# A change to a kernel

A Trainium2 kernel in raw Bass. Each change is traced through the code before it is run; then its result is given, and at the end why.

## The inputs

From the reference program:

~~~python
D_MODEL = 1024
BATCH = 1
SEQ = 1024
DEPTH = 2
DEC_BATCH = 8
DEC_SEQ = 8
PAST_LEN = 2048
PAGE_SIZE = 128
N_EVEN = (DEPTH + 1) // 2
N_ODD = DEPTH // 2
HEAD_DIM = 64
NSA_HEADS = 8
NSA_KV_HEADS = 2
NSA_GROUP = NSA_HEADS // NSA_KV_HEADS
CMP_BLOCK = 64
SEL_BLOCK = CMP_BLOCK
CMP_HIDDEN = 64
SEL_TOPK = 16
NSA_WINDOW = 512
SEL_FORCE = 1.0e4
SSM_HEADS = 8
SSM_HEAD_DIM = 64
SSM_D_INNER = SSM_HEADS * SSM_HEAD_DIM
SSM_GROUPS = 2
SSM_STATE = 128
SSM_CONV = 4
SSM_CHUNK = 128
SSM_CONV_DIM = SSM_D_INNER + 2 * SSM_GROUPS * SSM_STATE
SWA_HEADS = 16
SWA_KV_HEADS = 2
SWA_GROUP = SWA_HEADS // SWA_KV_HEADS
SWA_WINDOW = 128
FFN_HIDDEN = -(-8 * D_MODEL // (3 * 256)) * 256
Q_BLK = 128
RMS_EPS = 1e-6
NSA_WIDTH = NSA_HEADS * HEAD_DIM
NSA_KV_WIDTH = 2 * NSA_KV_HEADS * HEAD_DIM
EVEN_SPLITS = (NSA_WIDTH, NSA_KV_WIDTH, NSA_KV_WIDTH, NSA_KV_WIDTH, 3 * NSA_HEADS, SSM_D_INNER, SSM_CONV_DIM, SSM_HEADS)
EVEN_PROJ = sum(EVEN_SPLITS)
F32 = jnp.float32
~~~

The reference program's inputs, by name, type and shape:

~~~text
x_prompt: float32 [1, 1024, 1024]
x_sample: float32 [8, 8, 1024]
cache_nsa_cmp_kv: float32 [1, 160, 128, 2, 2, 64]
cache_nsa_slc_kv: float32 [1, 160, 128, 2, 2, 64]
state_nsa_win_kv: float32 [1, 8, 512, 2, 2, 64]
state_ssm: float32 [1, 8, 8, 64, 128]
state_ssm_conv: float32 [1, 8, 3, 1024]
state_swa_kv: float32 [1, 8, 128, 2, 2, 64]
page_table: int32 [8, 16]
norm_mix: float32 [2, 1024]
norm_ffn: float32 [2, 1024]
norm_final: float32 [1024]
w_in_even: float32 [1, 1024, 2848]
w_out_even: float32 [1, 1024, 1024]
cmp_pe_k: float32 [1, 64, 64]
cmp_w1_k: float32 [1, 64, 64, 64]
cmp_w2_k: float32 [1, 64, 64]
cmp_pe_v: float32 [1, 64, 64]
cmp_w1_v: float32 [1, 64, 64, 64]
cmp_w2_v: float32 [1, 64, 64]
ssm_conv_w: float32 [1, 4, 1024]
ssm_conv_b: float32 [1, 1024]
ssm_dt_bias: float32 [1, 8]
ssm_a_log: float32 [1, 8]
ssm_d: float32 [1, 8]
ssm_norm: float32 [1, 512]
w_in_odd: float32 [1, 1024, 1280]
w_out_odd: float32 [1, 1024, 1024]
swa_sinks: float32 [1, 16]
w_gate_up: float32 [2, 1024, 5632]
w_down: float32 [2, 2816, 1024]
~~~

## The kernel

This version passes the check below. Parts that the changes do not touch are left out, as marked.

~~~python
from contextlib import ExitStack
import numpy as np
import concourse.bass as bass
from concourse import mybir
F32 = mybir.dt.float32
F32R = mybir.dt.float32r
I32 = mybir.dt.int32
ALU = mybir.AluOpType
ACT = mybir.ActivationFunctionType
AX_X = mybir.AxisListType.X
P = 128
HALF = 64
D_MODEL = 1024
KC = D_MODEL // P
SEQ = 1024
NB = 8
DL = 8
TS = NB * DL
T = SEQ + TS
# ... lines 20 to 23 left out
NPAGE = PAST // PAGE
ALLPAGES = NB * NPAGE
HD = 64
# ... lines 27 to 29 left out
BLK = 64
NCB = PAST // BLK
PCB = SEQ // BLK
# ... lines 33 to 63 left out
XPAD = CONV - 1
XS0 = XPAD + SEQ
# ... lines 66 to 72 stand in the diff
def constants():
    f = np.float32
# ... lines 75 to 86 left out
    tc = np.arange(PT)[None, :, None] * P + p[:, None, None] - ((np.arange(PCB) + 1) * BLK - 1)[None, None]
# ... lines 88 to 93 left out
    c["dec_off"] = sl[:, None] * np.arange(BLK)[None]
    c["dec_blk"] = -sl[:, None] * (PAST + t[:, None] - BLK * np.arange(NCB)[None])
    dw = WIN0 + t[:, None] - np.arange(WIN0)[None]
    c["dec_win"] = np.where(dw <= WIN0, -sl[:, None] * dw, NEG)
    c["dec_cmp"] = -sl[:, None] * (PAST + t[:, None] - ((np.arange(NCB) + 1) * BLK - 1)[None])
    j = np.arange(TS)
    bp = np.arange(NB // 2)
# ... lines 101 to 142 left out
        self.engine, self.sem, self.n = engine, sem, 0
# ... lines 144 to 147 left out
def build(nc, d, const):
    ctx = ExitStack()
    with ctx:
# ... lines 151 to 153 left out
        def sem(name):
            if name not in sems:
                sems[name] = ctx.enter_context(nc.semaphore(name))
            return sems[name]
# ... lines 158 to 173 left out
        arena = sb("arena", [P, ARENA])
# ... lines 175 to 184 left out
        xT = at(x0, KC, T)
# ... lines 186 to 225 left out
        ps = ctx.enter_context(nc.psum_tensor("ps", [P, 8, 512], F32))
        stage_end = sem("stage_end")
# ... lines 228 to 231 left out
        unit_free = [sem("unit_free0"), sem("unit_free1")]
# ... lines 233 to 264 left out
        dense = []
# ... lines 266 to 299 left out
        DENSE0 = len(dense)
# ... lines 301 to 313 left out
        class Engine:
# ... lines 315 to 319 left out
            def end_stage(self, name):
                assert STAGES[self.stage] == name, name
                self.stage += 1
                self.ns.drain().then_inc(stage_end, 1)
                self.e.wait_ge(stage_end, 4 * self.stage)
# ... lines 325 to 335 left out
            def unit_start(self, s):
                if self.seen[s]:
                    self.e.wait_ge(unit_free[s], self.seen[s])
# ... lines 339 to 341 left out
            def unit_wait(self, s):
                self.seen[s] += 1
                self.e.wait_ge(unit_ready[s], self.seen[s])
# ... lines 345 to 348 left out
        BATCH = ((0, 80), (80, ALLPAGES))
# ... lines 350 to 376 left out
        dt_bias, a_exp = cst[:, 696:704], cst[:, 704:712]
# ... lines 378 to 413 left out
        def load(e, name, after=None):
            if after:
                e.wait_ge(stage_end, END[after])
# ... lines 417 to 454 left out
        class Pieces:
# ... lines 456 to 460 left out
            def one(self):
# ... lines 462 to 464 left out
                before = [o for o in range(p) if piece_bank(o) == piece_bank(p)]
# ... lines 466 to 482 left out
        class Evict:
            def __init__(self, e, act):
                self.e, self.act, self.n = e, act, 0
            def __call__(self, count=1):
                for _ in range(count):
# ... lines 488 to 493 left out
                    copy = nc.scalar.copy if self.act else nc.vector.tensor_copy
# ... lines 495 to 498 left out
                    if kind == "kv":
# ... lines 500 to 503 left out
                        copy(dst, src[0:n, 0:WCOL]).then_inc(done, 1)
                    elif kind == "q":
                        nc.scalar.mul(qT[:, u, a:b], src, HD ** -0.5).then_inc(done, 1)
                    elif kind == "z":
                        copy(zT[:, u, a:b], src).then_inc(done, 1)
                    elif b > SEQ:
                        copy(xbc[:, u, XPAD + a:XPAD + SEQ], src[:, 0:SEQ - a])
                        copy(tail[:, u, :, XPAD:], src[:, SEQ - a:].rearrange("p (b t) -> p b t", b=NB)).then_inc(done, 1)
                    else:
                        copy(xbc[:, u, XPAD + a:XPAD + b], src).then_inc(done, 1)
# ... lines 514 to 617 left out
        def values_pe(pe, batch):
            first, last = BATCH[batch]
# ... lines 620 to 624 left out
        def front_dve(dve, E):
# ... lines 626 to 629 left out
            def setup():
                loaded(dve, "setup_in")
                v.tensor_copy(sinkx.rearrange("p (h t) -> p h t", t=DL),
                              row40[0:1, 0:16].unsqueeze(2).to_broadcast([1, 16, DL])).then_inc(sem("front_dve"), 1)
# ... lines 634 to 890 left out
        def page_loads(e, pool_view, slot, first, count, semaphore):
# ... lines 892 to 938 left out
        def ssm_pe(pe, E, piece):
            def before(c):
# ... lines 941 to 1119 left out
        def scores_max_dve(dve, E):
# ... lines 1121 to 1125 left out
            v.tensor_tensor(s3, s3, cm.unsqueeze(2).to_broadcast([P, 64, PCB]), ALU.subtract).then_inc(sem("front_dve"), 1)
        def scores_p_dve(dve, E):
# ... lines 1128 to 1137 left out
            v.tensor_tensor(s3, s3, cden.unsqueeze(2).to_broadcast([P, 64, PCB]), ALU.mult).then_inc(sem("front_dve"), 1)
        def ssm_act(act, E, evict):
# ... lines 1140 to 1155 left out
            for b in range(NB):
# ... lines 1157 to 1159 left out
                nc.scalar.copy(s0t, ps[:, 4 * (1 - b % 2)]).then_inc(sem("s0t_ready"), 1)
# ... lines 1161 to 1340 left out
        def attn_dve(dve, E):
# ... lines 1342 to 1346 left out
            step_wait(dve, "pe", "turned")
# ... lines 1348 to 1416 left out
        def attn_act(act, E):
            act.wait_ge(sem("kt_tr"), 2)
            nc.scalar.copy(kW, ps[:, 3:6].rearrange("p b c -> p (b c)")[:, 0:T]).then_inc(sem("kt_w"), 1)
# ... lines 1420 to 1429 left out
            def base(ri):
                r, i, _ = UNITS[2 * ri]
                act.wait_ge(sem("at_cmp"), ri + 1)
                nc.scalar.copy(oN[:, r, toks(i)], ps[:, 6 + ri % 2, 256:384]).then_inc(sem("at_base"), 1)
            def factors(ri):
# ... lines 1435 to 1437 left out
                nc.scalar.copy(fac[ri % 2], ps[:, 6 + ri % 2, 2 * P:4 * P]).then_inc(sem("at_fac"), 1)
# ... lines 1439 to 1452 left out
        SEQ_AT = (0, 18944, 34328, 42096, 4096)
# ... lines 1454 to 1475 left out
        dec_off, pick = at(24128, 1, BLK)[:, 0], at(24192, 1, 24)[:, 0]
        pair_own, grow = at(24216, 1, 4)[:, 0], at(24220, NB // 2, 3)
        pc, selb = at(24232, NB // 2, NCB), at(24360, NB // 2, NCB + 1)
# ... lines 1479 to 1483 left out
        ds, dw = at(46192, NCB + 1, BLK), at(b0, 1, WIN0 + TS)[:, 0]
# ... lines 1485 to 1488 left out
        loads["dec_in"] = [(dec_cmp, const["dec_cmp"]), (dec_blk, const["dec_blk"]), (dec_off, const["dec_off"]),
# ... lines 1490 to 1492 left out
        last_bias = at(SEQ_AT[2] + P, NPAGE, 256)[:, :, 0:P]
# ... lines 1494 to 1496 left out
        NPAIR = NB // 2
        def key_groups(p, chunks):
            return [("k", b, j) for j in chunks for b in (2 * p, 2 * p + 1)]
        dgroups = key_groups(0, [0])
        for p in range(NPAIR):
            dgroups += key_groups(p, range(1, 5))
            if p == 0:
                dgroups += key_groups(1, [0])
            else:
                if p >= 2:
                    dgroups.append(("o", p - 2, 0))
# ... lines 1508 to 1514 stand in the diff
            return "dve" if kind == "p" and j % 2 == 0 else "act"
        def group_copied(e, k):
            name = copied_by(dgroups[k][0], dgroups[k][2])
            e.wait_ge(sem(f"dt_cp_{name}"), sum(copied_by(o[0], o[2]) == name for o in dgroups[:k + 1]))
        def dec_sp(sp):
            step_wait(sp, "pe", "turned")
# ... lines 1521 to 1533 left out
            turned(sp, 1)
            dec_pages(sp, 5, pages[2])
            pages = page_numbers(sp, mybir.EngineType.SP, 6)
            turned(sp, 3)
            dec_pages(sp, 6, pages)
            sp.wait_ge(sem("dt_pv"), 2)
            turned(sp, 6)
# ... lines 1541 to 1549 left out
        def dec_pool(pool, E):
            pool.wait_ge(sem("dt_c"), 1)
            for b in range(2, NB):
                if b == 5:
                    pages = page_numbers(pool, mybir.EngineType.Pool, 7)
                if b in (5, 6):
                    turned(pool, 2 * b - 9)
                if b == 7:
                    pool.wait_ge(sem("dt_pv"), 1)
                    dec_pages(pool, 7, pages)
                window_load(pool, b)
            pool.wait_ge(sem("dt_pv"), 3)
            pool.wait_ge(sem("dt_cp_dve"), sum(copied_by(o[0], o[2]) == "dve" for o in dgroups))
        def dec_pe(pe, E):
            loaded(pe, "dec_in")
            pe.wait_ge(sem("q_rows"), 1)
            for b in range(NB):
                part = slice(b % 2 * HD, (b % 2 + 1) * HD)
                nc.tensor.matmul(ps[part, 0, b // 2 * NCB:(b // 2 + 1) * NCB], qbd[:, b], kcT[:, b * NCB:(b + 1) * NCB],
# ... lines 1569 to 1575 left out
            def group(kind, b, j):
                k = done[0]
                assert dgroups[k] == (kind, b, j)
# ... lines 1579 to 1595 left out
            def score_pair(p, j):
                pair = [(b, slice(b % 2 * HD, (b % 2 + 1) * HD)) for b in (2 * p, 2 * p + 1)]
                group_copied(pe, dgroups.index(("k", 2 * p + 1, j)))
                for h in range(2):
                    for b, part in pair:
                        mm = nc.tensor.matmul(ps[part, j, h * 256:(h + 1) * 256], qbd[:, b],
                                              kt[b % 2][:, 4 * j + 2 * h:4 * j + 2 * h + 2].rearrange("p a b -> p (a b)"),
                                              start=True, stop=True)
                if j == 4:
                    for k in range(2):
                        for b, part in pair:
                            mm = nc.tensor.matmul(ps[part, 5, k * TS:(k + 1) * TS], qbd[:, b], knew[:, k], start=True, stop=True)
                mm.then_inc(sem("dt_qk"), 1)
# ... lines 1609 to 1614 stand in the diff
                            src = ds[:, 8 * j + 2 * i:8 * j + 2 * i + 2].rearrange("p a b -> p (a b)") if j < 4 \
                                else dw[:, i * P:(i + 1) * P]
# ... lines 1617 to 1624 left out
                if bp:
                    pe.wait_ge(sem("dt_ob"), bp)
# ... lines 1627 to 1635 left out
                if bp + 2 < NPAIR:
# ... lines 1637 to 1644 left out
                mm.then_inc(sem("dt_pv"), 1)
            def turn_out(bp):
                pe.wait_ge(sem("dt_ob"), bp + 1)
                bank = group("o", bp, 0)
                nc.tensor.transpose(bank[:, 0:P], ob_dec[bp % 2], ident[:]).then_inc(sem("dt_tr"), 1)
            turn_pair(0, 0)
            for p in range(NPAIR):
                for j in range(5):
                    if j < 4:
                        turn_pair(p, j + 1)
                    elif p == 0:
# ... lines 1656 to 1666 left out
                    if p >= 2 and j == 4:
                        pe.wait_ge(sem("dt_ob"), p - 1)
                    score_pair(p, j)
                    if p == 0 and j == 0:
                        pe.wait_ge(sem("dt_dve"), 3)
                        for bp in range(NPAIR):
                            mm = nc.tensor.matmul(ps[:, 5, 256:256 + NCB], pair_sum[:, 96 - 32 * bp:224 - 32 * bp], pc[:, bp],
                                                  start=bp == 0, stop=bp == NPAIR - 1)
# ... lines 1675 to 1678 left out
                            .then_inc(sem("dt_c"), 1)
                if p >= 2:
# ... lines 1681 to 1689 stand in the diff
                act.wait_ge(sem("dt_tr"), k + 1)
                if p:
                    act.wait_ge(sem("dt_qk"), 5 * (p - 1) + j + 1)
                nc.scalar.copy(kt[b % 2][:, 4 * j:4 * j + 4], ps[:, 6 + k % 2].rearrange("p (a b) -> p a b", a=4))\
                    .then_inc(sem("dt_cp_act"), 1)
        def copy_probs(e, copy, which, bp):
            for j in range(6):
                if copied_by("p", j) != which:
                    continue
                k = dgroups.index(("p", bp, j))
                e.wait_ge(sem("dt_tr"), k + 1)
                if bp:
                    e.wait_ge(sem("dt_pv"), bp)
                b4 = ps[:, 6 + k % 2].rearrange("p (a b) -> p a b", a=4)
                if j < 5:
                    i = copy(pts[:, 4 * j:4 * j + 4], b4)
                else:
                    copy(ptx[:, 0:2], b4[0:TS, 0:2])
                    i = copy(ptx[0:NCB, 2], b4[0:NCB, 2])
                i.then_inc(sem(f"dt_cp_{which}"), 1)
        def dec_act(act, E):
# ... lines 1711 to 1734 left out
            copy_probs(act, nc.scalar.copy, "act", 0)
# ... lines 1736 to 1738 left out
            for p in range(2, NPAIR):
# ... lines 1740 to 1747 left out
                copy_out(act, p - 2)
                copy_probs(act, nc.scalar.copy, "act", p - 1)
# ... lines 1750 to 1757 stand in the diff
            act.wait_ge(sem("dt_tr"), k + 1)
            for b in (2 * bp, 2 * bp + 1):
                for g in range(G):
# ... lines 1761 to 1763 left out
                    i = nc.scalar.copy(oN[half, :, t0:t0 + DL],
                                       ps[half, 6 + k % 2, c:c + 32].rearrange("p (r t) -> p r t", r=R0))
            i.then_inc(sem("dt_cp_act"), 1)
        def dec_dve(dve, E):
# ... lines 1768 to 1777 left out
            ch(v.tensor_tensor(pc, ps[:, 0, 0:P].rearrange("p (b n) -> p b n", b=4),
                               dec_cmp.unsqueeze(1).to_broadcast([P, 4, NCB]), ALU.add))
            ch(v.tensor_reduce(m4, pc, AX_X, ALU.max))
            v.tensor_tensor(gp, ps[:, 1, 0:96].rearrange("p (b n) -> p b n", b=4),
                            pick.unsqueeze(1).to_broadcast([P, 4, 24]), ALU.mult)
            v.tensor_tensor(pc, pc, m4.unsqueeze(2).to_broadcast([P, 4, NCB]), ALU.subtract).then_inc(sem("dt_dve"), 1)
# ... lines 1784 to 1788 left out
            v.tensor_tensor(pc, pc, d4.unsqueeze(2).to_broadcast([P, 4, NCB]), ALU.mult).then_inc(sem("dt_dve"), 1)
            v.memset(selb[:, :, NCB:], 0.0)
            dve.wait_ge(sem("dt_c"), 2)
            v.tensor_copy(imp, ps[:, 5, 256:256 + NCB]).then_inc(sem("dt_dve"), 1)
            v.tensor_tensor(pc, pc, grow[:, :, 0:1].to_broadcast([P, 4, NCB]), ALU.mult)
            dve.wait_ge(sem("dt_dve"), 4)
            def read_chunk(j):
                dve.wait_ge(sem("dt_qk"), j + 1)
                return v.tensor_tensor(ds[:, 8 * j:8 * j + 8], ps[:, j].rearrange("p (a c) -> p a c", c=BLK),
                                       dec_off.unsqueeze(1).to_broadcast([P, 8, BLK]), ALU.add)
# ... lines 1799 to 1806 left out
            v.tensor_tensor(sel_bd, imp.unsqueeze(1).to_broadcast([P, 4, NCB]),
                            pair_own.unsqueeze(2).to_broadcast([P, 4, NCB]), ALU.mult).then_inc(sem("dt_dve"), 1)
# ... lines 1809 to 1813 left out
            def finish(bp):
                o = ob_dec[bp % 2]
                dve.wait_ge(sem("dt_pv"), bp + 1)
                ch(v.tensor_scalar(o, ps[:, 5, P:2 * P], small[:, 4:5], None, ALU.mult))
                ch(v.scalar_tensor_tensor(out=o, in0=ps[:, 5, 2 * P:3 * P], scalar=small[:, 5:6], in1=o, op0=ALU.mult, op1=ALU.add))
                v.tensor_tensor(o, o, ps[:, 5, 3 * P:], ALU.add).then_inc(sem("dt_ob"), 1)
            for bp in range(NB // 2):
# ... lines 1821 to 1832 stand in the diff
                i = v.tensor_tensor(dw[:, WIN0:], ps[:, 5, TS:2 * TS], dec_new[:, bp], ALU.add)
                if bp == 0:
                    ch(i)
                    i = v.tensor_scalar(selb[:, :, 0:NCB], ps[:, 5, 384:512].rearrange("p (b n) -> p b n", b=4), -NEG, NEG,
                                        ALU.mult, ALU.add)
                i.then_inc(sem("dt_read"), 1)
                if bp == NPAIR - 1:
                    dve.wait_ge(sem("dt_read"), 2 * bp + 1)
                    v.tensor_tensor_reduce(ds[:, NCB], ds[:, NCB], selb[:, bp, NCB:].to_broadcast([P, BLK]), -1.0, -NEG,
                                           ALU.add, ALU.min, small[:, 7:8]).then_inc(sem("dt_bias"), 1)
                    dve.wait_ge(sem("dt_bias"), 2)
                    v.tensor_tensor_reduce(ds[:, 0:NCB].rearrange("p (a b) c -> p a (b c)", b=2),
                                           ps[:, 0:4].rearrange("p a (b c) -> p (a b) c", c=2 * BLK), last_bias, -1.0,
                                           small[:, 7:8], ALU.add, ALU.min, small[:, 0:1]).then_inc(sem("dt_m"), 1)
                    v.tensor_tensor(dw[:, 0:WIN0], ps[:, 4], dec_win, ALU.add).then_inc(sem("dt_read"), 1)
                elif bp:
                    v.tensor_tensor(ds[:, 0:NCB], ps[:, 0:4].rearrange("p a (b c) -> p (a b) c", c=BLK),
                                    dec_off.unsqueeze(1).to_broadcast([P, NCB, BLK]), ALU.add)
                    v.tensor_tensor(dw[:, 0:WIN0], ps[:, 4], dec_win, ALU.add).then_inc(sem("dt_read"), 1)
                dve.wait_ge(sem("dt_read"), 2 * bp + 2)
                if bp == 0:
                    ch(v.tensor_tensor(selb[:, :, 0:NCB], selb[:, :, 0:NCB], dec_blk.unsqueeze(1).to_broadcast([P, 4, NCB]),
                                       ALU.add))
                if bp < NPAIR - 1:
                    v.tensor_tensor_reduce(ds, ds, selb[:, bp].unsqueeze(2).to_broadcast([P, NCB + 1, BLK]), -1.0, -NEG,
# ... lines 1858 to 1862 left out
                for j in ((), (0, 1), (2,), (3,))[bp]:
                    v.scalar_tensor_tensor(out=zT[:, j], in0=zT[:, j], in1=rs_flat, scalar=cols[:, gain("ssm") + j:gain("ssm") + j + 1],
# ... lines 1865 to 1870 stand in the diff
                ch(v.tensor_tensor(small[:, 4:6], small[:, 4:6], grow[:, bp, 1:3], ALU.mult))
                copy_probs(dve, v.tensor_copy, "dve", bp)
# ... lines 1873 to 1875 left out
        def split_weights(pool, E, count):
            for _ in range(count):
                n = E.dense
                E.dense += 1
                s = n % WSLOTS
                last = n == len(dense) - 1
                if last:
                    pool.wait_ge(sem("w_end"), 16)
                else:
                    pool.wait_ge(wd_ready[s], wd_count[n])
                raw, lo = w_raw[s], w_lo[s]
                if last:
                    raw, lo = w_raw_end, w_lo_end
                    pool.wait_ge(*dense_done[n - WSLOTS])
                E.chain(nc.gpsimd.tensor_copy(w_hi[s], raw))
                nc.gpsimd.tensor_tensor(lo, raw, w_hi[s].bitcast(F32), ALU.subtract).then_inc(w_split, 1)
        def split_panel(pe, E, cols):
            n = E.dense
            E.dense += 1
            pe.wait_ge(w_split, n + 1)
            lo = w_lo[n % WSLOTS] if n < len(dense) - 1 else w_lo_end
            return [x.rearrange("p (k n) -> p k n", n=cols) for x in (w_hi[n % WSLOTS], lo)]
        def panel_used(E, s):
            dense_done.append((unit_ready[s], E.seen[s]))
        def split_unit(pe, E, s, n, w_of, x_of, before=None):
            E.unit_start(s)
            order = [(kind, k) for k in range(n) for kind in ("hh", "hl", "lh")]
            for m, (kind, k) in enumerate(order):
                if before:
                    before(kind, k)
                (wh, wl), (xh, xl) = w_of(k), x_of(k)
                w, x = {"hh": (wh, xh), "hl": (wh, xl), "lh": (wl, xh)}[kind]
# ... lines 1908 to 1914 stand in the diff
                    if part == 0:
                        E.unit_start(s)
                    for m, (kind, k) in enumerate(order):
                        if s == 0:
                            before(kind, k)
                        (wh, wl), (xh, xl) = w_of(s, k), x_of(k)
                        w, x = {"hh": (wh, xh), "hl": (wh, xl), "lh": (wl, xh)}[kind]
# ... lines 1922 to 1927 stand in the diff
                        between(s)
        def lead_down(pe, E, n, w_of, x_of, made):
            early = max(n - 2, 1)
            for s, chunks in ((0, range(n - 1)), (1, range(early)), (0, (n - 1,)), (1, range(early, n))):
                if 0 in chunks:
                    E.unit_start(s)
                for k in chunks:
                    made(k)
                    (wh, wl), (xh, xl) = w_of(s, k), x_of(k)
# ... lines 1937 to 1942 left out
        def parts_ready(pe, E, hi, lo):
            b_hi, b_lo = E.after(hi, KC), E.after(lo, KC)
            def before(kind, k):
# ... lines 1946 to 1949 left out
            return before
# ... lines 1951 to 1957 left out
        def late_sums_pe(pe, E, tokens=False):
# ... lines 1959 to 1981 left out
        def residual_act(act, E, g0):
            for u in range(KC):
                act.wait_ge(sem("x_new"), E.after("x_new") + 1)
                g = cols[:, g0 + u:g0 + u + 1]
                nc.scalar.activation(h_hi[u], xT[:, u], ACT.Copy, scale=g).then_inc(sem("h_hi"), 1)
                if u >= 2:
                    act.wait_ge(sem("acc_added"), E.after("acc_added") + 1)
                nc.scalar.activation(sq_part if u else acc_sq, xT[:, u], ACT.Square).then_inc(sem("x_sq"), 1)
        X_BACK = ((0, 1), (1, 4), (4, KC))
        def residual_dve(dve, E, g0=None, split=True, at_once=False, back=False):
# ... lines 1992 to 2000 left out
            def low(u):
                dve.wait_ge(sem("h_hi"), E.after("h_hi") + 1)
                v.scalar_tensor_tensor(out=h_lo[u], in0=xT[:, u], scalar=cols[:, g0 + u:g0 + u + 1],
                                       in1=h_hi[u].bitcast(F32), op0=ALU.mult, op1=ALU.subtract).then_inc(sem("h_lo"), 1)
            for u in range(KC):
# ... lines 2006 to 2008 left out
                for j, (a, b) in enumerate(SPLIT):
                    i = v.tensor_tensor(xT[:, u, a:b], xT[:, u, a:b], ps[:, 3 * (u % 2) + j, 0:b - a], ALU.add)
                i.then_inc(unit_free[u % 2], 1)
                if g0 is not None:
                    dve.wait_ge(unit_free[u % 2], E.seen[u % 2])
# ... lines 2014 to 2018 left out
            if g0 is not None:
# ... lines 2020 to 2023 left out
                for u in late[2:]:
# ... lines 2025 to 2050 stand in the diff
            first = parts_ready(pe, E, "h_hi", "h_lo")
            for kind, f, e in FSTEPS:
                if kind == "up":
                    hi, lo = split_panel(pe, E, WCOL)
                    if f == 0:
                        lead_pair(pe, E, lambda s, n: [w[:, n, s * P:(s + 1) * P] for w in (hi, lo)], h_of_split, first,
# ... lines 2057 to 2064 left out
                def made(k):
                    pe.wait_ge(sem("hidden_split"), hidden + k + 1)
                def act_of(k):
                    return a_hi[(f + k) % FG], a_lo[(f + k) % FG]
                if final and e == FC:
# ... lines 2070 to 2074 left out
                    final_pe(pe, E, e - f, halves_of, act_of, made)
                    continue
                for c in range(0, D_MODEL, n):
                    hi, lo = split_panel(pe, E, n)
                    cols_of = [slice(u * P, (u + 1) * P) for u in range(n // P)]
                    if c == 0:
                        lead_down(pe, E, e - f, lambda s, k: [w[:, k, cols_of[s]] for w in (hi, lo)], act_of, made)
# ... lines 2082 to 2084 left out
        def ffn_act(act, E):
            sums_act(act, E)
            for kind, k, _ in FSTEPS:
                if kind == "up":
# ... lines 2089 to 2091 left out
                    nc.scalar.copy(a_hi[k % FG], a_raw[k % FG]).then_inc(sem("hidden_hi"), 1)
        def ffn_dve(dve, E, g0, split):
            v = nc.vector
            for kind, k, e in FSTEPS:
                if kind == "up":
# ... lines 2097 to 2102 left out
                    i.then_inc(unit_free[0], 1)
                    dve.wait_ge(unit_free[0], E.seen[0])
# ... lines 2105 to 2109 left out
                    i.then_inc(unit_free[1], 1)
                    dve.wait_ge(unit_free[1], E.seen[1])
# ... lines 2112 to 2121 left out
        def proj1_pe(pe, E):
            first = parts_ready(pe, E, "h_hi", "h_lo")
# ... lines 2124 to 2154 left out
        def proj1_act(act, E):
# ... lines 2156 to 2158 left out
            for i in range(0, NT, 2):
                E.unit_wait(0)
                n = tile_n(i)
                nc.scalar.activation(kvt1[0:n, i], ps[0:n, 0, 0:WCOL], ACT.Copy, scale=rtok[0:n, i:i + 1])\
                    .then_inc(unit_free[0], 1)
            act.wait_ge(sem("kt1_tr"), 1)
            nc.scalar.copy(kT1[:, 0:SEQ], ps[:, 6:8].rearrange("p b c -> p (b c)")).then_inc(sem("kt1"), 1)
            act.wait_ge(sem("kt1_tr"), 2)
            nc.scalar.copy(kT1[:, SEQ:], ps[:, 6, 0:TS]).then_inc(sem("kt1"), 1)
        def proj1_dve(dve, E):
# ... lines 2169 to 2171 left out
            for kind, r in Q_UNITS:
                if kind == "q":
                    for s in range(2):
# ... lines 2175 to 2178 left out
                        i.then_inc(unit_free[s], 1)
                    continue
                for i in range(1, NT, 2):
                    E.unit_wait(1)
                    v.tensor_scalar(kvt1[:, i], ps[:, 3, 0:WCOL], rtok[:, i:i + 1], None, ALU.mult).then_inc(unit_free[1], 1)
# ... lines 2184 to 2208 left out
        ATTN_END = {"qk": len(UNITS), "exp": 2 * len(UNITS), "pv": len(UNITS), "ot": len(UNITS) // 2,
                    "oT": len(UNITS) // 2, "o": len(UNITS) // 2, "s": len(UNITS) // 2}
        def after_attn(e, name, n):
            e.wait_ge(sem(f"at_{name}"), ATTN_END[name] + n)
# ... lines 2213 to 2215 left out
            return ps[:, 2 * (n % 2):2 * (n % 2) + 2]
        def eight(two):
# ... lines 2218 to 2226 stand in the diff
                    kind, u = items[n]
                    if kind == "unit":
# ... lines 2229 to 2241 left out
                if u is not None:
                    r, i2 = U1[u]
                    after_attn(pe, "exp", u + 1)
# ... lines 2245 to 2255 left out
                if u is not None:
# ... lines 2257 to 2259 left out
                    if u >= 2:
                        after_attn(pe, "o", u - 1)
# ... lines 2262 to 2270 left out
                    after_attn(pe, "s", u + 1)
                    for ii in range(2):
                        for g in range(G):
                            k = 2 * ii + g
                            mm = nc.tensor.matmul(ps[g * HD:(g + 1) * HD, 6 + u % 2, (2 + ii) * P:(3 + ii) * P],
                                                  den6[u % 6][:, k:k + 1].to_broadcast([P, HD]), ident[:], start=True, stop=True)
# ... lines 2277 to 2302 left out
        def swa_copy(e, copy, u, ii):
# ... lines 2304 to 2310 left out
            copy(dst, src).then_inc(sem(f"sw_copied{ii}"), 1)
# ... lines 2312 to 2387 left out
        def swa_act(act, E):
            for n in range(N1 + 4):
                u = unit_at(n - 3)
                if u is not None:
                    swa_copy(act, nc.scalar.copy, u, 1)
                u = unit_at(n - 4)
                if u is not None:
                    after_attn(act, "ot", u + 1)
                    if u >= 2:
                        after_attn(act, "o", u - 1)
                    nc.scalar.copy(fac1[u % 2], ps[:, 6 + u % 2, 256:512]).then_inc(sem("at_oT"), 1)
# ... lines 2399 to 2403 left out
                if u is not None:
# ... lines 2405 to 2407 left out
                    E.chain(nc.scalar.copy(s1[u % 3][:, :, 2 * P].rearrange("p (i g) -> p i g", i=2),
                                           sinks[:, r].unsqueeze(1).to_broadcast([P, 2, 2])))
                    act.wait_ge(sem("sw_scored"), n)
                    if u >= 6:
                        after_attn(act, "ot", u - 5)
# ... lines 2413 to 2418 left out
            after_attn(act, "o", len(U1))
        def swa_pool(pool, E):
            pool.wait_ge(sem("kt1"), 2)
            store(pool, rows(d["swa_prompt"][0, 0]), kvt1[:, PT - 1])
            for b in range(NB):
                store(pool, rows(d["swa_sample"][0, b])[WIN1 - DL:], kvt1[b * DL:(b + 1) * DL, PT])
            after_attn(pool, "qk", 1)
            E.chain(nc.gpsimd.memset(qbd1, 0.0))
            for g in range(G):
                half = slice(g * HD, (g + 1) * HD)
                i = nc.gpsimd.tensor_copy(qbd1[half, :, g * HD:(g + 1) * HD].rearrange("p b (r t) -> p b r t", r=R1),
                                          qT1[half, :, SEQ:].rearrange("p r (b t) -> p b r t", b=NB))
            i.then_inc(sem("sd_pool"), 1)
            pool.wait_ge(sem("sd_dve"), 1)
            for b in range(0, NB, 2):
                i = nc.gpsimd.tensor_tensor(sd1[:, b:b + 2], sd1[:, b:b + 2],
                                            small[:, 48 + b:50 + b].unsqueeze(2).to_broadcast([P, 2, WIN1 + TS]), ALU.subtract)
            i.then_inc(sem("sd_pool"), 1)
            pool.wait_ge(sem("sd_dve"), 2)
            for b in range(0, NB, 2):
# ... lines 2439 to 2444 stand in the diff
            for r in range(OUT_FIRST[1]):
                after_attn(pool, "o", (r + 1) * (PT // 2))
                nc.gpsimd.tensor_copy(o_hi[1][r], oT1[:, r]).then_inc(sem("o_hi"), 1)
                pool.wait_ge(sem("o_hi"), KC + r + 1)
                for a, b in O_PARTS:
                    i = nc.gpsimd.tensor_tensor(o_lo[1][r][:, a:b], oT1[:, r, a:b], o_hi[1][r][:, a:b].bitcast(F32), ALU.subtract)
                i.then_inc(sem("o_lo"), 1)
# ... lines 2452 to 2455 left out
        yo = [at(c0 + k * D_MODEL, D_MODEL, 1)[:, :, 0] for k in range(NT)]
        def fin_tiles(j):
# ... lines 2458 to 2463 stand in the diff
                pe.wait_ge(sem("acc_done"), sums0 + j + 1)
# ... lines 2465 to 2469 left out
            def turn_out(i):
                n = tile_n(i)
                pe.wait_ge(sem("hg"), KC * (i // 3 + 1))
                if i >= 2:
                    pe.wait_ge(sem("y_half0"), i - 1)
                    pe.wait_ge(sem("y_half1"), i - 1)
                for c in range(KC):
                    mm = nc.tensor.transpose(ps[0:n, FIN_BANKS[i % 2][c // 4], (c % 4) * P:(c % 4 + 1) * P],
                                             spot_b[c][:, toks(i)], ident[:])
                mm.then_inc(sem("y_tr"), 1)
            def final_chunk(j, u, k):
# ... lines 2481 to 2503 stand in the diff
                        sums(j - 1)
                    if j and u + 1 in OUT_AFTER:
                        turn_out(fin_tiles(j - 1)[OUT_AFTER.index(u + 1)])
            sums(2)
            for i in fin_tiles(2):
                turn_out(i)
# ... lines 2510 to 2515 left out
        def final_dve(dve, E):
# ... lines 2517 to 2532 left out
                i.then_inc(sem("rtok_done"), 1)
# ... lines 2534 to 2540 stand in the diff
                    if j and u == 2:
# ... lines 2542 to 2548 left out
        def final_act(act, E):
# ... lines 2550 to 2559 left out
            for j, (a, b) in enumerate(FIN):
                for u in range(KC):
# ... lines 2562 to 2564 left out
                    nc.scalar.activation(sq2[u % 2][:, 0:b - a] if u else acc_sq[:, a:b], xT[:, u, a:b], ACT.Square)\
                        .then_inc(sem("x_sq"), 1)
                    nc.scalar.activation(spot_b[u][:, a:b], xT[:, u, a:b], ACT.Copy, scale=cols[:, g0 + u:g0 + u + 1])\
# ... lines 2568 to 2581 left out
        o_of = {0: lambda k: oN[:, k] if k < R0 else zT[:, k - R0], 1: lambda k: oT1[:, k]}
        o_hi = {0: h_lo[0:6] + o_hi_end, 1: r_d}
        o_lo = {0: oz_lo, 1: h_lo}
        def ffn_gain(l):
            return gain("mix", 1) if l == 0 else gain("final")
        @block.tensor
        def _(pe):
# ... lines 2589 to 2597 stand in the diff
            out_pe(pe, E, 1)
            ffn_pe(pe, E, final=True)
            E.end_stage("dense")
        @block.scalar
        def _(act):
            E = Engine(act, nc.scalar, "act")
# ... lines 2604 to 2610 stand in the diff
            residual_act(act, E, ffn_gain(0))
            E.seen = [E.seen[0] + KC // 2 + FC + len(FGROUPS) * KC // 2] * 2
# ... lines 2613 to 2618 left out
            E.end_stage("dense")
        @block.vector
        def _(dve):
            E = Engine(dve, nc.vector, "dve")
# ... lines 2623 to 2629 stand in the diff
            proj1_dve(dve, E)
# ... lines 2631 to 2634 left out
            E.end_stage("dense")
        @block.gpsimd
        def _(pool):
            E = Engine(pool, nc.gpsimd, "pool")
# ... lines 2639 to 2649 stand in the diff
        def _(sp):
            sent = [0]
# ... lines 2652 to 2660 left out
            def dense_weights(upto):
                while dense_sent[0] < upto:
                    n = dense_sent[0]
                    last = n == len(dense) - 1
# ... lines 2665 to 2667 left out
                    for dst, src in dense[n](w):
                        sp.dma_start(dst, src).then_inc(sem("w_end") if last else wd_ready[n % WSLOTS], 16)
                    dense_sent[0] += 1
# ... lines 2671 to 2677 stand in the diff
                    sp.wait_ge(sem("x_back"), 16 * k)
                sp.dma_start(xT[:, a:b], d["x_spill"].rearrange("p (c t) -> p c t", c=KC)[:, a:b])\
                    .then_inc(sem("x_back"), 16)
            dense_weights(DENSE0 - 3)
            sp.wait_ge(sem("token_sums"), 1)
            load(sp, "bias1_in")
            dense_weights(DENSE0 + 1)
            sp.wait_ge(*dense_done[DENSE0 - 1])
            load(sp, "raw1_in")
            sp.wait_ge(sem("sw_scored"), POS["values"] + 1)
            dense_weights(len(dense))
# ... lines 2689 to 2693 left out
def kernel(**inputs):
# ... lines 2695 to 2710 left out
    return tuple(got[f"out_{name}"] for name, _ in OUTPUTS)
~~~

## The check

Each version is built for the chip and then run in the instruction-level simulator with its race detector on. The run must end, and the outputs must be finite and agree with the reference within bounds. A version can fail by a data race, a semaphore race, a deadlock, NaN or inf, wrong values, a read of memory that it has not written, or a refusal by the build. The simulator fills memory that was never written with NaN and refuses most reads of bytes that still belong to an earlier tile.

## Change 1, to the kernel above

~~~diff
--- before.py
+++ after.py
@@ -66,7 +66,7 @@
 XW = XS0 + NB * (XPAD + DL)
 ARENA = 48304
 LD = 8
-STAGES = ["mix", "dense"]
+STAGES = ["dense"]
 END = {name: 4 * (n + 1) for n, name in enumerate(STAGES)}
 def slopes(n):
     return 2.0 ** (-8.0 * np.arange(1, n + 1) / n)
@@ -1508,7 +1508,7 @@
                 dgroups += [("p", p - 1, j) for j in range(6)]
                 if p + 1 < NPAIR:
                     dgroups += key_groups(p + 1, [0])
-        dgroups += [("o", 2, 0)] + [("p", NPAIR - 1, j) for j in range(6)] + [("o", 3, 0)]
+        dgroups += [("p", NPAIR - 1, 0), ("o", 2, 0)] + [("p", NPAIR - 1, j) for j in range(1, 6)] + [("o", 3, 0)]
         def turned(e, b):
             e.wait_ge(sem("dt_tr"), dgroups.index(("k", b, 4)) + 1)
         def copied_by(kind, j):
@@ -1609,6 +1609,8 @@
             def values(bp):
                 pe.wait_ge(sem("dt_e"), bp + 1)
                 for j in range(6):
+                    if bp == NPAIR - 1 and j == 1:
+                        turn_out(2)
                     bank = group("p", bp, j)
                     if j < 5:
                         for i in range(4):
@@ -1681,9 +1683,8 @@
                     turn_out(p - 2)
                 if p:
                     values(p - 1)
-            turn_out(2)
             values(3)
-            turn_out(3)
+            return turn_out
         def copy_keys(act, p, j):
             for b in (2 * p, 2 * p + 1):
                 k = dgroups.index(("k", b, j))
@@ -1750,8 +1751,15 @@
             exp_selected(3, 0)
             exp_selected(3, 1)
             exp_window(3)
+            turned(act, NB - 1)
+            act.wait_ge(sem("dt_pv"), NPAIR - 1)
+            cast_out(act, 0, 0)
             copy_out(act, 2)
             copy_probs(act, nc.scalar.copy, "act", 3)
+            act.wait_ge(sem("dt_ob"), 2)
+            cast_out(act, 0, 1)
+            act.wait_ge(sem("dt_pv"), NPAIR)
+            cast_out(act, 0, 2)
             copy_out(act, 3)
         def copy_out(act, bp):
             k = dgroups.index(("o", bp, 0))
@@ -1821,12 +1829,6 @@
                 dve.wait_ge(sem("dt_qk"), 5 * (bp + 1))
                 if bp == 0:
                     dve.wait_ge(sem("dt_c"), 3)
-                if bp == NPAIR - 1:
-                    dve.wait_ge(sem("dt_pv"), 2)
-                    v.tensor_tensor(last_bias.rearrange("p a (b c) -> p a b c", c=BLK),
-                                    dec_off.unsqueeze(1).unsqueeze(1).to_broadcast([P, NCB // 2, 2, BLK]),
-                                    selb[:, bp, 0:NCB].rearrange("p (a b) -> p a b", b=2).unsqueeze(3)
-                                    .to_broadcast([P, NCB // 2, 2, BLK]), ALU.add).then_inc(sem("dt_bias"), 1)
                 if bp:
                     dve.wait_ge(sem("dt_tr"), dgroups.index(("p", bp - 1, 5)) + 1)
                 v.tensor_tensor(ds[:, NCB], ps[:, 5, 0:TS], dec_new[:, bp], ALU.add)
@@ -1865,6 +1867,12 @@
                                            op0=ALU.mult, op1=ALU.mult)
                 if bp:
                     finish(bp - 1)
+                if bp == NPAIR - 2:
+                    dve.wait_ge(sem("dt_pv"), 2)
+                    v.tensor_tensor(last_bias.rearrange("p a (b c) -> p a b c", c=BLK),
+                                    dec_off.unsqueeze(1).unsqueeze(1).to_broadcast([P, NCB // 2, 2, BLK]),
+                                    selb[:, NPAIR - 1, 0:NCB].rearrange("p (a b) -> p a b", b=2).unsqueeze(3)
+                                    .to_broadcast([P, NCB // 2, 2, BLK]), ALU.add).then_inc(sem("dt_bias"), 1)
                 dve.wait_ge(sem("dt_e"), bp + 1)
                 ch(v.tensor_tensor(small[:, 2:3], small[:, 2:3], small[:, 6:7], ALU.add))
                 ch(v.reciprocal(small[:, 4:6], small[:, 2:4]))
@@ -1908,7 +1916,7 @@
                 for j, (a, b) in enumerate(SPLIT):
                     mm = nc.tensor.matmul(ps[:, 3 * s + j, 0:b - a], w, x[:, a:b], start=m == 0, stop=m == len(order) - 1)
             mm.then_inc(unit_ready[s], 1)
-        def lead_pair(pe, E, w_of, x_of, before, between=None):
+        def lead_pair(pe, E, w_of, x_of, before, between=None, first=None):
             parts = [[(kind, k) for k in range(KC) for kind in ("hh", "lh")], [("hl", k) for k in range(KC)]]
             for part, order in enumerate(parts):
                 for s in range(2):
@@ -1922,6 +1930,8 @@
                         for j, (a, b) in enumerate(SPLIT):
                             mm = nc.tensor.matmul(ps[:, 3 * s + j, 0:b - a], w, x[:, a:b], start=part == 0 and m == 0,
                                                   stop=part == 1 and m == KC - 1)
+                        if first and part == 0 and s == 0 and m == 1:
+                            first()
                     if part:
                         mm.then_inc(unit_ready[s], 1)
                     elif between:
@@ -2025,26 +2035,32 @@
                     low(u)
                 if split and at_once:
                     low(KC - 1)
-        OUT_FIRST = (0, KC - 1)
-        def out_pe(pe, E, l):
+        OUT_FIRST = (3, KC - 1)
+        OUT_ORDER = ((4, 6, 5, 7, 0, 1, 2, 3), tuple(range(KC)))
+        def out_pe(pe, E, l, first=None):
+            order = OUT_ORDER[l]
             before = parts_ready(pe, E, "o_hi", "o_lo")
             for m in range(4):
                 hi_w, lo_w = split_panel(pe, E, WCOL)
                 if m == 0:
-                    lead_pair(pe, E, lambda s, k: [w[:, k, s * P:(s + 1) * P] for w in (hi_w, lo_w)],
-                              lambda k: (o_hi[l][k], o_lo[l][k]), before)
+                    lead_pair(pe, E, lambda s, k: [w[:, order[k], s * P:(s + 1) * P] for w in (hi_w, lo_w)],
+                              lambda k: (o_hi[l][order[k]], o_lo[l][order[k]]), before, first=first)
                 for s in range(2 if m else 0):
                     c = slice(s * P, (s + 1) * P)
                     split_unit(pe, E, s, KC, lambda k: (hi_w[:, k, c], lo_w[:, k, c]), lambda k: (o_hi[l][k], o_lo[l][k]))
                 panel_used(E, 1)
+        def cast_out(act, l, p):
+            k = OUT_ORDER[l][p]
+            act.wait_ge(sem("o_hi"), l * KC + p)
+            nc.scalar.copy(o_hi[l][k], o_of[l](k)).then_inc(sem("o_hi"), 1)
         def out_act(act, E, l):
-            for k in range(OUT_FIRST[l], KC):
-                act.wait_ge(sem("o_hi"), l * KC + k)
-                nc.scalar.copy(o_hi[l][k], o_of[l](k)).then_inc(sem("o_hi"), 1)
+            for p in range(OUT_FIRST[l], KC):
+                cast_out(act, l, p)
         def out_dve(dve, E, l):
-            for k in range(OUT_FIRST[l], KC):
-                dve.wait_ge(sem("o_hi"), l * KC + k + 1)
-                dve.wait_ge(sem("o_lo"), l * KC + k)
+            for p in range(KC - 1 if l else 0, KC):
+                k = OUT_ORDER[l][p]
+                dve.wait_ge(sem("o_hi"), l * KC + p + 1)
+                dve.wait_ge(sem("o_lo"), l * KC + p)
                 o = o_of[l](k)
                 nc.vector.tensor_tensor(o_lo[l][k], o, o_hi[l][k].bitcast(F32), ALU.subtract).then_inc(sem("o_lo"), 1)
         def ffn_pe(pe, E, final=False):
@@ -2218,9 +2234,9 @@
             return two.rearrange("p a (b t) -> p (a b) t", t=P)
         def swa_pe(pe, E):
             pe.wait_ge(sem("kt1"), 2)
-            pe.wait_ge(unit_free[0], E.seen[0])
-            pe.wait_ge(unit_free[1], E.seen[1])
             for n in range(N1 + 4):
+                if n < 2:
+                    pe.wait_ge(unit_free[n], E.seen[n])
                 if n < N1:
                     if n >= 2:
                         pe.wait_ge(sem("sw_scored"), n - 1)
@@ -2439,6 +2455,7 @@
                 i = nc.gpsimd.tensor_tensor(sd1[:, b:b + 2], sd1[:, b:b + 2],
                                             small[:, 8 + b:10 + b].unsqueeze(2).to_broadcast([P, 2, WIN1 + TS]), ALU.mult)
             i.then_inc(sem("sd_pool"), 1)
+            split_weights(pool, E, 1)
             pool.wait_ge(sem("sw_scored"), POS["values"] + 1)
             pool.wait_ge(stored, 16 * stores[0])
             O_PARTS = [(a, min(a + 272, T)) for a in range(0, T, 272)]
@@ -2458,6 +2475,9 @@
             return range(3 * j, 3 * j + 3)
         def fin_roots(j):
             return [(P, slice(3 * j, min(3 * j + 3, PT)))] + ([(TS, slice(PT, NT))] if j == 2 else [])
+        FIN_AHEAD = 5
+        def fin_bank(j, u):
+            return (6, 7, 0, 1, 2, 3, 4, 5)[u] if j == 0 else (KC * j + u) % 3
         def final_pe(pe, E, n, w_of, x_of, made):
             sums0 = E.after("acc_done", len(FIN))
             def sums(j):
@@ -2481,23 +2501,26 @@
                 a, b = FIN[j]
                 (wh, wl), (xh, xl) = w_of(u, k), x_of(k)
                 for m, (w, x) in enumerate(((wh, xh), (wh, xl), (wl, xh))):
-                    mm = nc.tensor.matmul(ps[:, (KC * j + u) % 3, 0:b - a], w, x[:, a:b], start=k == 0 and m == 0,
+                    mm = nc.tensor.matmul(ps[:, fin_bank(j, u), 0:b - a], w, x[:, a:b], start=k == 0 and m == 0,
                                           stop=k == n - 1 and m == 2)
                 return mm
-            for s in range(2):
-                pe.wait_ge(unit_free[s], E.seen[s])
+            for u in range(FIN_AHEAD):
+                if u == 2:
+                    pe.wait_ge(unit_free[0], E.seen[0])
+                for k in range(n - 1):
+                    if u == 0:
+                        made(k)
+                    final_chunk(0, u, k)
+            made(n - 1)
             for j in range(len(FIN)):
                 for u in range(KC):
-                    if j or u >= 3:
+                    if j:
                         pe.wait_ge(sem("fin_free"), KC * j + u - 2)
-                    for k in range(n if j or u >= 3 else 0):
+                    elif u == FIN_AHEAD:
+                        pe.wait_ge(unit_free[1], E.seen[1])
+                    for k in range(n if j or u >= FIN_AHEAD else 0):
                         mm = final_chunk(j, u, k)
-                    if j == 0 and u == 0:
-                        for k in range(n):
-                            made(k)
-                            for v in range(3 if k < n - 1 else 0):
-                                final_chunk(0, v, k)
-                    if j == 0 and u < 3:
+                    if j == 0 and u < FIN_AHEAD:
                         mm = final_chunk(0, u, n - 1)
                     mm.then_inc(sem("fin"), 1)
                     if j and u == 1:
@@ -2534,7 +2557,7 @@
             for j, (a, b) in enumerate(FIN):
                 for u in range(KC):
                     dve.wait_ge(sem("fin"), KC * j + u + 1)
-                    v.tensor_tensor(xT[:, u, a:b], xT[:, u, a:b], ps[:, (KC * j + u) % 3, 0:b - a], ALU.add)\
+                    v.tensor_tensor(xT[:, u, a:b], xT[:, u, a:b], ps[:, fin_bank(j, u), 0:b - a], ALU.add)\
                         .then_inc(sem("fin_free"), 1)
                     if u:
                         add_square(j, u - 1)
@@ -2589,9 +2612,8 @@
             E = Engine(pe, nc.tensor, None)
             front_pe(pe, E)
             attn_pe(pe, E)
-            dec_pe(pe, E)
-            E.end_stage("mix")
-            out_pe(pe, E, 0)
+            turn_out = dec_pe(pe, E)
+            out_pe(pe, E, 0, lambda: turn_out(NPAIR - 1))
             ffn_pe(pe, E)
             proj1_pe(pe, E)
             swa_pe(pe, E)
@@ -2604,7 +2626,6 @@
             front_act(act, E)
             attn_act(act, E)
             dec_act(act, E)
-            E.end_stage("mix")
             out_act(act, E, 0)
             residual_act(act, E, gain("ffn", 0))
             ffn_act(act, E)
@@ -2623,7 +2644,6 @@
             front_dve(dve, E)
             attn_dve(dve, E)
             dec_dve(dve, E)
-            E.end_stage("mix")
             out_dve(dve, E, 0)
             residual_dve(dve, E, gain("ffn", 0), back=True)
             ffn_dve(dve, E, ffn_gain(0), split=True)
@@ -2639,11 +2659,9 @@
             front_pool(pool, E)
             attn_pool(pool, E)
             dec_pool(pool, E)
-            split_weights(pool, E, 1)
-            E.end_stage("mix")
-            split_weights(pool, E, DENSE0 - 1)
+            split_weights(pool, E, DENSE0)
             swa_pool(pool, E)
-            split_weights(pool, E, len(dense) - DENSE0)
+            split_weights(pool, E, len(dense) - DENSE0 - 1)
             E.end_stage("dense")
             pool.wait_ge(stored, 16 * stores[0])
         @block.sync
@@ -2671,7 +2689,7 @@
             front_sp(sp, weights)
             dec_sp(sp)
             dense_weights(1)
-            sp.wait_ge(stage_end, END["mix"])
+            sp.wait_ge(sem("dt_pv"), NPAIR)
             dense_weights(WSLOTS)
             for k, (a, b) in enumerate(X_BACK):
                 if k:
~~~

### Trace

Step 1. Hunks in order.
- `STAGES` loses "mix", so `END` has only "dense".
- `dgroups`: ("p",3,0) moves ahead of ("o",2,0), changing their banks, 6 or 7.
- `values(3)` calls `turn_out(2)` at j=1. `dec_pe` returns `turn_out`, and `turn_out(3)` moves into `lead_pair` through `first`.
- `dec_act` gains three `cast_out` calls, waiting on dt_tr, dt_pv, dt_ob.
- The `last_bias` write moves from trip 3 to trip 2 on DVE, right after `finish(1)`; its first dt_bias increment goes with it.
- `OUT_ORDER`, `cast_out`, and new loops in `out_act` and `out_dve` touch o_hi and o_lo.
- `swa_pe` splits its two `unit_free` waits over n=0 and n=1.
- `swa_pool` takes one `split_weights`. Final: `fin_bank`, `FIN_AHEAD` = 5.
- The four `end_stage("mix")` calls go, and SP waits for dt_pv 4 instead.

Step 2. Decode groups. Does each producer still meet its copier? PE now emits p(3,0), o2, p(3,1)..p(3,5), o3. `copied_by` gives p0, p2, p4 to DVE and the rest to Activation. Activation runs `copy_out(act, 2)`, then probabilities 1, 3, 5, then `copy_out(act, 3)`: the act subsequence of the list. DVE runs 0, 2, 4. Both find k through `dgroups.index`, so banks follow. The assertion in `group` sees k in list order: `turn_out(2)` falls between j=0 and j=1, and `turn_out(3)` comes last.

Step 3. Can the early `turn_out(2)` deadlock? It waits for dt_ob 3, given by `finish(2)` in DVE trip 3, before that trip's `copy_probs`. `finish(2)` waits for dt_pv 3, from `values(2)`, already complete in PE order. There is no cycle. `cast_out(act, 0, 0)` waits for dt_pv 3, likewise ahead of `values(3)`. Casts 0 and 1 need nothing from Activation's later copies: dt_ob 2 is `finish(1)`. Cast 2 waits for dt_pv 4, whose probabilities Activation has already copied. `copy_out(act, 3)` then needs `turn_out(3)`, which comes after panel 0 is split and o_hi reaches 1. SP sends panel 0 after `dec_sp`. Pool splits it after dt_pv 3 and all DVE copies, none of which need `turn_out(3)`. The chain advances.

Step 4. Banks under `lead_pair`. Part 0 with s=0 writes banks 0, 1, 2 before `first`. Their last decode reader is the trip-3 reduction over `ps[:, 0:4]`, before dt_m and before the exponentials behind dt_e 4, which `values(3)` awaits. `finish(3)` may still read bank 5, but s=0 avoids it. After m=1, `turn_out(NPAIR - 1)` waits for dt_ob 4, the increment on `finish(3)`'s last bank-5 read. Only afterwards does s=1 write banks 3, 4, 5. The transpose is in 6 or 7, outside both units. That closes the conflict.

Step 5. Are the cast sources final? Positions 0..3 map to k = 4, 6, 5, 7, hence zT 0, 2, 1, 3.
- DVE scales zT by `((), (0, 1), (2,), (3,))[bp]`. zT 0 and 1 are done in trip 1; dt_pv 3 needs trip-2 scores, later on the DVE queue.
- zT 2 is done in trip 2 before `finish(1)` raises dt_ob to 2, the wait of cast 1.
- zT 3 is done in trip 3, before dt_ob 4 and hence before the transpose that `copy_out(act, 3)` awaits; cast 3 follows it.
- Position 4 reads oN 0, whose sample columns are written by Activation itself. It waits for o_hi 4, set by cast 3, which follows `copy_out(3)` in the strict FIFO. The Trainium skill's PSUM page calls the ScalarE queue strict FIFO, and cast 3 is an intervening instruction whose completion is awaited.

Step 6. Index agreement. `lead_pair` passes position k to `before`, while weights and activations both use `order[k]`. Later units use natural k after all eight parts were awaited. `out_dve` waits for o_hi p+1 and writes `o_lo[l][k]`. For l=1 the order is identity: Pool makes 0..6, DVE and Activation make 7. The counts hold.

Step 7. Cast destinations. `o_hi` layer 0 is `h_lo[0:6] + o_hi_end`. Position 0 writes h_lo[4] after all K transposes and dt_pv 3; position 2 writes h_lo[5] after dt_pv 4. The placement of `h_lo`, `oz_lo`, `ob_dec`, the weight slots and `x0` is left out, so overlaps with live decode data cannot be decided. After dt_pv 4 little decode data remains live: ob_dec, small, oN and zT. The SP loads of panels and of xT's first chunk rest on that.

Step 8. Does the earlier `last_bias` write hit live pages? It covers the upper 128 of each 256 in the slot at 34328. Its guard dt_pv 2 is unchanged, and `finish(1)` has just waited for the same value. The lost ordering is dt_qk 20 and the pair-2 probability transposes. Sequence 7 loads after only dt_pv 1, suggesting other space, though the slot map is unseen. selb[:, 3] was finished in trip 0. Both dt_bias increments come from DVE in order, and the reader waits for 2.

Step 9. `swa_pe`. n=0 writes banks 0 and 1, inside unit 0, after unit_free[0]. n=1 writes banks 2 and 3, spanning both units, after both waits. Later trips follow in PE order. The operand risk is that n=0 reads a qT1 row from the last unit 1; `items` and `Q_UNITS` are partly hidden, but a first item using the last projection would be odd.

Step 10. Early split in `swa_pool`. Counts are DENSE0, 1, len-DENSE0-1, summing to len. SP sends index DENSE0 by `dense_weights(DENSE0 + 1)` before raw1_in, so no cycle appears. Whether raw1 shares w_hi or w_lo of that slot is hidden. This is a real residual risk.

Step 11. Final banks. For j=0, u=0..7 uses 6, 7, 0, 1, 2, 3, 4, 5. u=0 and 1 use no unit bank; u=2 first waits for unit_free[0]; u=5 waits for unit_free[1]. `made(k)` precedes each first use, and `made(n - 1)` precedes the last chunks. Earlier sums in 6 and 7 should be consumed before hidden values exist, though that consumer is omitted. For j=1, u=0 is bank 2, previously j=0 u=4: fin_free 6 covers index 4. u=1 is bank 0 (index 2), u=2 is bank 1 (index 3), and u=3 is bank 2 with fin_free 9 covering index 8. `turn_out` waits for hg 8, after all eight DVE additions, so banks 3..6 are free. `sums(0)` waits for acc_done. DVE reads through the same `fin_bank`.

Step 12. Removed stage. The remaining `end_stage("dense")` has stage 0 and waits for 4 from four engines. No printed line uses `END["mix"]` after the change.

Step 13. Weighing. No printed line yields a certain fault. The remaining danger is a race over hidden arena overlaps after the barrier's removal. The riskiest visible access is unit 1 writing bank 5, closed by `pe.wait_ge(sem("dt_ob"), bp + 1)` in `turn_out(3)`. The forecast is a pass.

Verdict before the run: it passes the check (chance of passing: 75 in 100).

### Result

The version failed with a data race.

~~~text
RaceCondition: Single-core race (core 0)
READ(arena) without proper synchronization with prior op WRITE(arena) which is DVE instruction #1363, but this READ is only synchronized with DVE instructions through #1360.
Prior Instruction I-22795 : DVE TensorScalarPtr out=[dt.float32@arena_set+34464:[[48304, 128], [1, 352]]] in=[dt.float32@ps_set+2560:[[4096, 128], [1, 352]], 0.125, dt.float32@rstd_set+736:[[1104, 128], [1, 352]]] op0=AluOpType.mult reverse0=False op1=AluOpType.mult reverse1=False apply_transpose=False is_tensor_scalar_addr=False is_scalar_tensor_tensor=True is_tensor_tensor_scan=False negate_second_output=False  update:S[unit_free1]++1
Current Instruction I-24779 :  PL TensorCopy wait:S[chain_pool]>=110 out=[dt.float32@arena_set+15872:[[48304, 64], [128, 8], [1, 64]]] in=[dt.float32@arena_set+27136:[[48304, 64], [8, 8], [1088, 8], [1, 8]]] 
~~~

## Trying a fix

The prior instruction is DVE's 352-column write from bank 5 that raises unit_free1. The message's 34464 minus 736 gives 33728. Pool's read starts at 27136; less SEQ, 1024, that is 26112. Seven rows of 1088 separate them, so row 7 of qT1, from the last unit-1 projection, may be unfinished when swa_pool copies all eight rows into qbd1. Pool waits only for at_qk's first new count. Before the change both unit_free waits preceded it; the split loop leaves unit_free[1] until n=1, so that count no longer covers row 7. Pool needs that wait. Taking PE's traced count, as dense_done does, keeps n=0 early; waiting for a second at_qk count could deadlock if left-out item 1 needs qbd1. No other printed wait uses the first new at_qk count.

~~~diff
--- before.py
+++ after.py
@@ -2233,5 +2233,7 @@
         def eight(two):
             return two.rearrange("p a (b t) -> p (a b) t", t=P)
+        swa_q_done = []
         def swa_pe(pe, E):
+            swa_q_done.append((unit_free[1], E.seen[1]))
             pe.wait_ge(sem("kt1"), 2)
             for n in range(N1 + 4):
@@ -2441,4 +2443,5 @@
             after_attn(pool, "qk", 1)
             E.chain(nc.gpsimd.memset(qbd1, 0.0))
+            pool.wait_ge(*swa_q_done[0])
             for g in range(G):
                 half = slice(g * HD, (g + 1) * HD)
~~~

PE is traced before Pool, so the count exists. DVE reaches it without Pool's qbd1, and later unit_free[1] increments follow PE's same wait, so neither deadlock nor semaphore race should arise. Unit 0's projections remain covered by at_qk. The main risk is a second fault behind this one: the early weight split and the final banks rest on left-out placements and readers. A pass is more likely than not. Chance of passing: 73 in 100.

The patched version passed the check.

The pass confirms that Pool's missing order on row 7 was the fault; the patched version was not run on a chip. The added wait cures it and gives up no overlap the program could safely keep: the `memset` stays ahead of it, and the copy needs all eight rows. That the first new `at_qk` count comes from PE's trip n=0 rests on left-out lines of `swa_pe`; the message and the pass agree with it. The deadlock feared from a second `at_qk` count rests on left-out items. The other hunks passed only together.

## Why change 1 failed

The deciding rule is the message's: a read must be synchronized with the earlier write. Before the change, PE's two `unit_free` waits ahead of the `swa_pe` loop protected the copy, because the first score step carried both to Pool. The Trainium skill's architecture overview says that engines run independently and that unsynchronized access to the same memory is a real hazard, so a chip could copy stale queries into `qbd1`.

The trace in hindsight. Step 9 failed. It examined the split waits only for PE's own banks and operands at n=0, and closed the operand question with "would be odd". It never asked which other engine used the first score step as proof of both waits. Step 10 entered `swa_pool` but looked only at the moved split: its counts, SP's sends and the slot. The printed lines sufficed to raise the question: `after_attn(pool, "qk", 1)`, then a copy from `qT1[half, :, SEQ:]`. The increment of `at_qk` and the write of `qT1` themselves stand in left-out lines.

Step 13 repeated the miss: it placed the remaining danger in hidden arena overlaps, while this race lies between a printed wait and a printed read.

The risks left open in steps 7 and 10 are unchanged in the patched version, and the simulator reported none of them there.

To carry over. When a wait is moved later or split across loop trips on one engine, list every other engine that waits, directly or through a third, on an increment that the moved wait used to precede, and check whether what that engine then reads or writes relied on the moved wait.
